# A change to a kernel

A Trainium2 kernel in raw Bass. Each change is traced through the code before it is run; then its result is given, and at the end why.

## The inputs

From the reference program:

~~~python
D_MODEL = 1024
BATCH = 1
SEQ = 512
DEPTH = 1
DEC_BATCH = 8
DEC_SEQ = 1
PAST_LEN = 4096
PAGE_SIZE = 128
MIX_WIDTH = D_MODEL
POOL_WIDTH = MIX_WIDTH // 2
POOL_WINDOWS = (2, 4, 8, 16)
POOL_GROUPS = len(POOL_WINDOWS)
POOL_GROUP_DIM = POOL_WIDTH // POOL_GROUPS
POOL_BUF = max(POOL_WINDOWS) - 1
SSD_WIDTH = MIX_WIDTH - POOL_WIDTH
SSD_HEAD_DIM = 64
SSD_HEADS = SSD_WIDTH // SSD_HEAD_DIM
SSD_GROUPS = 2
SSD_STATE = 64
SSD_CONV = 4
SSD_CHUNK = 128
SSD_BC = SSD_GROUPS * SSD_STATE
CONV_DIM = SSD_WIDTH + 2 * SSD_BC
IN_DIM = POOL_WIDTH + SSD_WIDTH + CONV_DIM + SSD_HEADS
N_EXPERT_GROUPS = 4
EXPERTS_PER_GROUP = 8
EXPERT_TOP_K = 2
EXPERT_FF = 256
PLE_DIM = 256
EPS = 1e-6
kernel_name = 'hybrid_pool_ssd_hmoe_step'
~~~

The reference program's inputs, by name, type and shape:

~~~text
x_prompt: float32 [1, 512, 1024]
x_sample: float32 [8, 1, 1024]
p_prompt: float32 [1, 1, 512, 256]
p_sample: float32 [1, 8, 1, 256]
state_pool: float32 [1, 8, 15, 512]
state_conv: float32 [1, 8, 3, 768]
state_ssm: float32 [1, 8, 8, 64, 64]
norm_mix: float32 [1, 1024]
w_in: float32 [1, 1024, 1800]
pool_lin_w: float32 [1, 4, 128, 128]
pool_lin_b: float32 [1, 4, 128]
pool_scale: float32 [1, 512]
conv_w: float32 [1, 4, 768]
conv_b: float32 [1, 768]
dt_bias: float32 [1, 8]
a_log: float32 [1, 8]
d_skip: float32 [1, 8]
ssd_norm: float32 [1, 512]
w_out: float32 [1, 1024, 1024]
norm_ffn: float32 [1, 1024]
router_grp_w: float32 [1, 1024, 4]
router_grp_b: float32 [1, 4]
router_exp_w: float32 [1, 1024, 32]
router_exp_b: float32 [1, 32]
exp_w_gate: float32 [1, 4, 8, 1024, 256]
exp_w_up: float32 [1, 4, 8, 1024, 256]
exp_w_down: float32 [1, 4, 8, 256, 1024]
norm_ple: float32 [1, 1024]
ple_gate_w: float32 [1, 1024, 1024]
ple_gate_b: float32 [1, 1024]
ple_proj_w: float32 [1, 256, 1024]
norm_final: float32 [1024]
~~~

## The kernel

This version passes the check below. Parts that the changes do not touch are left out, as marked.

~~~python
import concourse.bass as bass
from concourse import mybir
from contextlib import ExitStack
F32 = mybir.dt.float32
BF16 = mybir.dt.bfloat16
I32 = mybir.dt.int32
U32 = mybir.dt.uint32
ALU = mybir.AluOpType
ACT = mybir.ActivationFunctionType
AX = mybir.AxisListType
P = 128
D = 1024
KT = D // P
SEQ, NS = 512, 8
TOK = SEQ + NS
HALF = TOK // 2
NT = 5
ROWS = [128, 128, 128, 128, NS]
TAIL = [4, 0, 1, 2, 3]
ORDER = [0, 1, 4, 2, 3]
OUT_BANKS = [(2, 3), (0, 1), (2, 2), (0, 1), (2, 3)]
NL = 40
PP_BANKS = [0, 1, 2, 3, 0, 1, 2, 3, 1, 3]
EMPTY = 4096
# ... lines 25 to 31 left out
NE, FF, PLE = 32, 256, 256
S = 64
EXTRA = 2 * TOK // S
NB = NE + EXTRA
U = 4
NBT = NB + 2 * U
NP_ = NBT // 2
MAIN = NE // 2
NBX = NBT - NE
HEAD = 24
HP = HEAD // 2
# ... lines 43 to 45 left out
    return (b + 4) % NGU if b < HEAD else (b - HEAD) % U
def dn_slot(b):
    return b % NDN if b < HEAD else (b - HEAD) % U
# ... lines 49 to 54 stand in the diff
    0, 128, 256, 384, 512, 576, 640, 672, 736, 746, 748)
C_POWER = C_EPS + 1
NCONST = 760
DTP = 32
DTN = P + NS
def shape_constants(np):
# ... lines 61 to 72 left out
    c[:, C_IOTA:C_IOTA + S] = np.arange(S)
    for t in range(NT):
        for k in range(2):
            c[:, C_TOKID + 2 * t + k] = 2 * (t * P + i) + k - EMPTY
# ... lines 77 to 81 left out
def build(nc, a, o):
    ctx = ExitStack()
    with ctx:
        def sem(name):
            return ctx.enter_context(nc.semaphore(name))
# ... lines 87 to 99 left out
        R_x = region(NT * D)
# ... lines 101 to 107 left out
        R_row = region(2 * D)
        R_tb = region(2 * D)
        R_g = region(2 * D)
# ... lines 111 to 114 left out
        R_d3 = region(2 * D)
        R_pos = region(2 * NT * S + 2 * NT * NBX)
        R_actT = region(4 * S)
        mem = ctx.enter_context(nc.sbuf_tensor("mem", [P, top[0]], F32))
        def at(off, *shape, rows=P):
            n = 1
            for s in shape:
                n *= s
            view = mem[0:rows, off:off + n]
            if len(shape) == 2:
                view = view.rearrange("p (a b) -> p a b", b=shape[1])
            if len(shape) == 3:
                view = view.rearrange("p (a b c) -> p a b c", b=shape[1], c=shape[2])
            return view
        const = at(R_const, NCONST)
        ident = const[:, C_ID:C_ID + P]
        ones = const[:, C_ONES:C_ONES + P]
        eps = const[:, C_EPS:C_EPS + 1]
        h1 = at(R_x, NT, D)
# ... lines 134 to 141 left out
        dn = [at(r, 2, D) for r in (R_dn, R_dn + DN, R_samp + 1024, R_d3, R_aT + GU)]
        assert R_row - R_xc >= 2 * GU and R_xc - R_aT >= GU + DN
        w_out = at(R_gu + 2 * GU, KT, D)
        aT = at(R_aT, KT, TOK)
        mixT = aT
        xbc = at(R_xbc, XT, SEQ + TAPS - 1)
        zs = at(R_z, 4, TOK)
        v = at(R_v, NG, BUF + TOK)
# ... lines 150 to 155 stand in the diff
        fin = at(R_g + 1568, 4, NST)
        stage_c = at(R_gu + 6400, CONV, rows=11)
        stage_v = at(R_gu + 7168, PW, rows=23)
# ... lines 159 to 176 left out
        win = [at(R_g + i * 528, 528) for i in range(2)]
        acsT, dtT, RL = tri[:, 0:P], tri[:, P:2 * P], tri[:, 2 * P:3 * P]
        dx = tri[:, 3 * P:3 * P + 4 * (2 * NS + 1)].rearrange("p (t b) -> p t b", b=2 * NS + 1)
        pp = [at(R_dn + t * D, D) for t in range(4)] + [at(R_d3, D)]
        w_pp = at(R_aT, 2, D)
        pT = at(R_aT + 2 * D, 2, TOK)
        w_ple = at(R_xc, KT, D)
        bfin = at(R_samp + 1024, D)
        bple = at(R_samp + 2048, D)
        uTr = at(R_tb, 2, KT * P)
        uT = at(R_tb, 2, KT * P)
        posh = at(R_pos, 2 * NT, S)
        blkx = at(R_pos + 2 * NT * S, 2 * NT, NBX)
        G = at(R_g, 2, D)
        sg = mem[S:2 * S, R_act:R_act + 2 * FF].rearrange("p (a b) -> p a b", b=FF)
        act_tok = mem[S:2 * S, R_dt:R_dt + 2 * FF].rearrange("p (a b) -> p a b", b=FF)
        actT = at(R_actT, 2, 2 * S)
        ysb = at(R_row, 2, D)
        Yg = at(R_gu, 2 * NT, D)
        yout = at(R_gu + 2 * NT * D, NT, D)
# ... lines 197 to 207 left out
        rstd = small(24)
# ... lines 209 to 223 left out
        g_ffn = vec[:, V_GFN:V_GFN + KT]
        ss0 = small(NT)
        wgt = small(NT, 2)
# ... lines 227 to 238 left out
        L = rout(NT, NL)
        gmax = rout(NT, 8)
        gidx = rout(NT, 8).bitcast(U32)
        m4 = rout(NT, 4)
        ex4 = rout(NT, 4)
        es = rout(NT, 8)
        ev = rout(NT, 8)
        eidx = rout(NT, 8).bitcast(U32)
        gf = rout(NT)
        gw = rout(NT)
        eid = rout(NT, 2)
        e21 = rout(NT)
        rk = rout(NT, 2)
        rq = rout(NT, 2)
        rr = rout(NT, 2)
        ovt = rout(NT, 2)
        cmp0 = rout(NT, 2)
        ohs = rout(NT * 16).bitcast(BF16)
        bef = rout(P // 2).bitcast(BF16)
# ... lines 258 to 263 left out
        oh = rout(NT, 2 * NE, base=ro2)
        tmp = rout(NT, 2 * NE, base=ro2)
        assert ro2[0] <= R_dt + 2 * TOK
        int_w = ctx.enter_context(nc.sbuf_tensor("int_w", [P, NE], I32))
        rank_i = int_w[:, 0:2 * NT].rearrange("p (t k) -> p t k", k=2)
        out_all = ctx.enter_context(nc.sbuf_tensor("out_all", [P, NP_], I32))
        idx_all = ctx.enter_context(nc.sbuf_tensor("idx_all", [P, NP_], I32))
# ... lines 271 to 274 left out
        PS = [ctx.enter_context(nc.psum_tensor(f"PS{i}", [P, 512], F32)) for i in range(8)]
        u_dram = nc.dram_tensor("u_rows", (TOK, D), F32).ap()
        y_dram = nc.dram_tensor("choice_rows", (2 * TOK, D), F32).ap()
# ... lines 278 to 319 left out
        own_dve = sem("own_dve")
        own_pool = sem("own_pool")
        s_M_ready = sem("s_M_ready")
        s_T_done = sem("s_T_done")
        s_Y_done = sem("s_Y_done")
# ... lines 325 to 330 stand in the diff
        s_tab_ready = sem("s_tab_ready")
        s_aT_ready = sem("s_aT_ready")
        s_xg_ready = sem("s_xg_ready")
# ... lines 334 to 340 left out
        s_cnt_taken = sem("s_cnt_taken")
# ... lines 342 to 370 left out
        s_lg_out = sem("s_lg_out")
# ... lines 372 to 376 left out
        s_outp_out = sem("s_outp_out")
# ... lines 378 to 382 left out
        s_rt_a = sem("s_rt_a")
        s_rt_b = sem("s_rt_b")
# ... lines 385 to 392 left out
        s_uT_ready = sem("s_uT_ready")
# ... lines 394 to 411 left out
        g_full = [sem(f"g_full{i}") for i in range(2)]
        y_written = [sem(f"y_written{i}") for i in range(2)]
        u_stored = [sem(f"u_stored{i}") for i in range(2)]
# ... lines 415 to 417 left out
        def _(sp):
# ... lines 419 to 422 left out
            sp.dma_start(const, a["consts"]).then_inc(ld_const, 16)
            for t in range(NT):
                src = a["x_prompt"][0, t * P:(t + 1) * P, :] if t < 4 else a["x_sample"][:, 0, :]
                sp.dma_start(h1[0:ROWS[t], t, :], src).then_inc(ld_x[t], 16)
# ... lines 427 to 433 left out
            def load_gate_up(slot, src_e):
                sp.dma_start(gu[slot][:, 0:KT, :], a["exp_w_gate"][src_e].rearrange("a (p k) f -> p (a k) f", p=P)
                             ).then_inc(w_full[slot], 16)
                sp.dma_start(gu[slot][:, KT:2 * KT, :], a["exp_w_up"][src_e].rearrange("a (p k) f -> p (a k) f", p=P)
                             ).then_inc(w_full[slot], 16)
            def load_down(slot, src_e):
                sp.dma_start(dn[slot], a["exp_w_down"][src_e].rearrange("a (k p) n -> p (a k) n", p=P)
                             ).then_inc(d_full[slot], 16)
# ... lines 442 to 503 left out
            sp.dma_start(bfin, a["norm_final"].unsqueeze(0).to_broadcast((P, D))).then_inc(ld_bias, 16)
            sp.dma_start(bple, a["ple_gate_b"].to_broadcast((P, D))).then_inc(ld_bias, 16)
            for q in range(2):
                sp.wait_ge(y_written[q], m * 16 + (HP // 2 + 1) * 16)
# ... lines 508 to 529 left out
        def _(pe):
# ... lines 531 to 572 left out
            for half in range(2):
                pe.wait_ge(ld_wa[half], 16)
# ... lines 575 to 728 left out
            def out_product(i, h, k):
                return pe.matmul(PS[OUT_BANKS[i][h]][:, :], mix_col(k, ORDER[i]), w_out[:, k, h * 512:(h + 1) * 512],
# ... lines 731 to 736 left out
            def sample_product(bank, col, w, ks=range(KT)):
                for k in ks:
                    for q in range(4):
                        ins = pe.matmul(bank[32 * q:32 * q + NS, 0:D // 4], col(k, 4), w[:, k, q * (D // 4):(q + 1) * (D // 4)],
# ... lines 741 to 761 left out
            def out_samples():
                pe.wait_ge(s_outp_out, 2)
                sample_product(PS[OUT_BANKS[2][0]], mix_col, w_out).then_inc(s_outp_done, 2)
            def h_rows(i, half):
                t = ORDER[i]
                R = ROWS[t]
                pe.wait_ge(s_outp_out, 2 * i + half + 1)
                if i >= 1:
                    pe.wait_ge(s_uTr_out, 2 * i - 1 + half)
                for q in range(4):
                    k = 4 * half + q
                    ins = transpose(PS[4 + half][:, q * P:q * P + R], h1[0:R, t, k * P:(k + 1) * P], R)
                ins.then_inc(s_uTr_done, 1)
            def route(i):
                R = ROWS[ORDER[i]]
                if i == 0:
                    pe.wait_ge(s_outp_out, 4)
                    pe.wait_ge(ld_rt, 48)
                else:
                    pe.wait_ge(s_lg_out, i)
# ... lines 782 to 787 left out
            def count(i):
                pe.wait_ge(s_oh_ready, i + 1)
                if i >= 1:
                    pe.wait_ge(s_pos_ready, i)
                for j in range(i + 1):
                    ins = pe.matmul(PS[7][:, i * NE:(i + 1) * NE], bef if j == i else oneb, ohs[:, j * NE:(j + 1) * NE],
                                    start=(j == 0), stop=(j == i))
                ins.then_inc(s_cnt_done, 1)
# ... lines 796 to 800 left out
            def fill_slots(i):
                pe.wait_ge(s_pos_ready, i + 1)
                for k in range(2):
                    j = 2 * ORDER[i] + k
                    choice = oh[:, ORDER[i], k * NE:(k + 1) * NE].rearrange("p (b q) -> p q b", q=2)
                    for q in range(2):
                        ins = pe.matmul(PS[1][q * S:(q + 1) * S, 0:MAIN], posh[:, j, :], choice[:, q, :],
                                        start=(i == 0 and k == 0), stop=(i == NT - 1 and k == 1))
                if i == NT - 1:
                    ins.then_inc(s_tab_done, 1)
            def fill_extra_slots():
                pe.wait_ge(s_slot_ready, 1)
                for j in range(2 * NT):
                    for q in range(2):
                        ins = pe.matmul(PS[3][q * S:(q + 1) * S, MAIN:NP_], posh[:, j, :],
# ... lines 816 to 821 stand in the diff
                if j == 0:
                    pe.wait_ge(ld_p, 32)
                if j >= 4:
# ... lines 825 to 840 left out
            pe.wait_ge(s_outp_out, 4)
# ... lines 842 to 845 left out
            count(0)
            out_half(3, 1, 0, KT)
            route(2)
            count(1)
            pe.wait_ge(s_outp_out, 6)
# ... lines 851 to 853 left out
            count(2)
            out_half(4, 1, 0, 2)
            route(3)
            h_rows(4, 0)
# ... lines 858 to 869 stand in the diff
                    k = 4 * half + q
                    ins = transpose(PS[6 + half][:, q * P:(q + 1) * P], G[:, slot, :].rearrange("s (p k) -> s k p", k=KT)[:, k, :], P)
                ins.then_inc(s_T_done, 1)
            def gate_up(slot, s):
                for k in range(KT):
                    rows_k = uT[:, s // 2, k * P + (s % 2) * S:k * P + (s % 2) * S + S]
                    pe.matmul(PS[0][0:S, 0:FF], rows_k, gu[slot][:, k, :], start=(k == 0), stop=(k == KT - 1))
                    ins = pe.matmul(PS[1][S:2 * S, 0:FF], rows_k, gu[slot][:, KT + k, :], start=(k == 0), stop=(k == KT - 1))
                ins.then_inc(s_up_done, 1)
            def act_rows(s):
                for f in range(2):
                    ins = pe.transpose(PS[2][:, f * S:(f + 1) * S], act_tok[:, s % 2, f * P:(f + 1) * P], ident[S:2 * S, S:2 * S])
                ins.then_inc(s_actT_done, 1)
            def act_rows_looped(s):
                for f in range(2):
                    ins = pe.matmul(PS[2][:, f * S:(f + 1) * S], act_tok[:, s % 2, f * P:(f + 1) * P], ident[S:2 * S, S:2 * S],
                                    start=True, stop=True)
                ins.then_inc(s_actT_done, 1)
            def down(slot, s):
                for f in range(2):
                    for h in range(2):
# ... lines 891 to 902 stand in the diff
                pe.wait_ge(w_full[gu_slot(b)], 32 * (b // NGU + 1))
                gate_up(gu_slot(b), b % 4)
                if b >= 1:
                    pe.wait_ge(s_actT_ready, b)
                    pe.wait_ge(d_full[dn_slot(b - 1)], 16 * ((b - 1) // NDN + 1))
# ... lines 908 to 916 stand in the diff
            n = pe.value_load(nloop[0:1, 0:1], min_val=(NE - HEAD) // U, max_val=(NB - HEAD) // U)
            with pe.Fori(0, n) as i:
                for s in range(U):
                    if s % 2 == 0:
                        pe.wait_ge(s_uT_ready, i * U + (HEAD + s + 2))
                    pe.wait_ge(w_full[s], i * 32 + 32 * (LOOP_GU[s] + 1))
                    gate_up(s, s)
                    pe.wait_ge(s_actT_ready, i * U + (HEAD + s))
                    pe.wait_ge(d_full[(s - 1) % U], i * 16 + 16 * (LOOP_DN[(s - 1) % U] + (s >= 1)))
# ... lines 926 to 932 stand in the diff
            pe.wait_ge(s_actT_ready, n * U + HEAD)
            pe.wait_ge(d_full[3], n * 16 + 16 * LOOP_DN[3])
            pe.wait_ge(s_ysb_free, n * U + (HEAD - 1))
            down(3, 3)
            def h2_rows(i):
                t = TAIL[i]
                R = ROWS[t]
                for half in range(2):
                    pe.wait_ge(s_f_h2, 2 * i + half + 1)
                    if i >= 1:
                        pe.wait_ge(s_f_vT, 2 * i - 1 + half)
                    for q in range(4):
                        k = 4 * half + q
                        ins = transpose(PS[6 + half][:, q * P:q * P + R], h1[0:R, t, k * P:(k + 1) * P], R)
# ... lines 947 to 980 left out
        def _(act):
            step = Steps(act, own_act)
            A = act.activation
            act.dma_start(vec, a["vec"]).then_inc(ld_vec, 16)
            root_d = 1.0 / D ** 0.5
            act.wait_ge(ld_const, 16)
            for t in range(NT):
                act.wait_ge(ld_x[t], 16)
                A(junk[0:ROWS[t], :], h1[0:ROWS[t], t, :], ACT.Square, scale=root_d,
                  accum_out=ss[0:ROWS[t], t:t + 1]).then_inc(s_squares, 1)
# ... lines 991 to 995 left out
            act.dma_start(rbias, a["rb"].to_broadcast((P, NL))).then_inc(ld_rt, 16)
            def out(j):
# ... lines 998 to 1005 left out
                elif kind == "dt":
# ... lines 1007 to 1014 left out
            def tap(i, m):
# ... lines 1016 to 1019 left out
                A(xc[:, m, 0:SEQ], xbc[:, m, 0:SEQ], ACT.Identity, bias=vec[:, V_CB + m:V_CB + m + 1],
                  scale=vec[:, V_CW + m:V_CW + m + 1]).then_inc(s_tap, 1)
# ... lines 1022 to 1080 left out
            def pool_scale(g):
                act.wait_ge(s_pool_done, g + 1)
                for h in range(2):
                    ins = A(v[:, g, BUF + h * HALF:BUF + (h + 1) * HALF], PS[4 + 2 * (g % 2) + h][:, 0:HALF], ACT.Identity,
                            bias=pbs[:, g:g + 1], scale=vec[:, V_PS + g:V_PS + g + 1])
                ins.then_inc(s_mixP_ready, 1)
            def square_y(t):
                act.wait_ge(s_gated, t + 1)
                A(zs[:, t, 0:SEQ], y[:, t, :], ACT.Square)
                A(zs[:, t, SEQ:TOK], ys[:, t, :], ACT.Square).then_inc(s_sq_out, 1)
# ... lines 1091 to 1102 left out
            for g in range(2):
                act.wait_ge(s_gn_done, g + 1)
                for h in range(2):
                    A(rsg[:, g, h * HALF:(h + 1) * HALF], PS[4 + 2 * g + h][:, 0:HALF], ACT.Ln,
                      bias=eps, scale=1.0 / (2 * P)).then_inc(s_gn_ln, 1)
            act.wait_ge(s_gn_ln, 4)
            for g in range(2):
                A(rsg[:, g, :], rsg[:, g, :], ACT.Exp, scale=-0.5).then_inc(s_gn_out, 1)
            act.wait_ge(st_fin, 16)
            def half_square(i, h):
# ... lines 1113 to 1119 stand in the diff
                    step(A(ss0[0:R, i:i + 1], ss[0:R, 5 + 2 * i:6 + 2 * i], ACT.Identity, bias=eps[0:R, :]))
                else:
                    squares.then_inc(s_squares, 1)
                    act.wait_ge(s_squares, NT + i + 1)
            def store_row(i):
                t = ORDER[i]
                R = ROWS[t]
                act.wait_ge(s_rstd_u, i + 1)
                if i >= 2:
                    act.wait_ge(u_stored[i % 2], 16 * (i // 2))
                A(row[0:R, i % 2, :], h1[0:R, t, :], ACT.Copy, scale=rstd[0:R, 5 + t:6 + t]).then_inc(s_u_ready, 1)
                act.wait_ge(s_u_ready, i + 1)
                act.dma_start(u_dram[t * P:t * P + R, :], row[0:R, i % 2, :]).then_inc(u_stored[i % 2], 16)
# ... lines 1133 to 1139 left out
            act.wait_ge(s_rt_a, 1)
            step(A(ex4, ex4, ACT.Exp))
            A(e21, e21, ACT.Exp).then_inc(s_rt_b, 1)
            def silu_gate(s):
                A(sg[:, s % 2, :], PS[0][0:S, 0:FF], ACT.Silu).then_inc(s_sg_ready, 1)
            def take_y(s):
                rows = slice((s % 2) * S, (s % 2) * S + S)
                A(ysb[rows, s // 2, 0:512], PS[4][0:S, :], ACT.Copy)
                A(ysb[rows, s // 2, 512:1024], PS[5][S:2 * S, :], ACT.Copy).then_inc(s_ysb_free, 1)
            for b in range(HEAD):
                act.wait_ge(s_up_done, b + 1)
                silu_gate(b)
                if b >= 1:
                    act.wait_ge(s_Y_ready, b)
                    if b % 2 and b >= 5:
                        act.wait_ge(y_written[(b // 2) % 2], 16 * (b // 4))
                    take_y((b - 1) % 4)
            act.wait_ge(s_rt_ready, 1)
            n = act.value_load(nloop[0:1, 0:1], min_val=(NE - HEAD) // U, max_val=(NB - HEAD) // U)
            with act.Fori(0, n) as i:
                for s in range(U):
# ... lines 1161 to 1163 left out
                    if s % 2:
                        act.wait_ge(y_written[s // 2], i * 16 + 16 * (HP // 2))
# ... lines 1166 to 1168 left out
            def pp_out(j):
                t, h = TAIL[j // 2], j % 2
                R = ROWS[t]
                act.wait_ge(s_pp_done, j + 1)
                A(pp[t][0:R, h * 512:(h + 1) * 512], PS[PP_BANKS[j]][0:R, :], ACT.Copy).then_inc(s_pp_out, 1)
            def norm_h2(i):
                t = TAIL[i]
                R = ROWS[t]
                for h in range(2):
                    hh = slice(h * 512, (h + 1) * 512)
                    act.wait_ge(s_f_h2, 2 * i + h + 1)
                    squares = A(yout[0:R, t, hh], h1[0:R, t, hh], ACT.Square, scale=root_d, accum_out=t_sq[0:R, i, h:h + 1])
                    if h == 0:
                        step(squares)
                        step(A(t_part[0:R, i:i + 1], t_sq[0:R, i, 0:1], ACT.Identity, bias=eps[0:R, :]))
                squares.then_inc(s_squares, 1)
            def pieces(i):
                return [(0, 512), (512, 1024)] if i < NT - 1 else [(0, 512), (512, 768), (768, 1024)]
            def sigmoid(i, j):
                t = TAIL[i]
                lo, hi = pieces(i)[j]
                gate = Yg[0:ROWS[t], 2 * t, lo:hi]
                act.wait_ge(s_f_gb, 2 * i + j + 1)
                A(gate, gate, ACT.Sigmoid).then_inc(s_f_sig, 1)
            def square_h3(i, j):
                t = TAIL[i]
                R = ROWS[t]
                lo, hi = pieces(i)[j]
                act.wait_ge(s_f_h3, 2 * i + j + 1)
                squares = A(Yg[0:R, 2 * t + 1, lo:hi], h1[0:R, t, lo:hi], ACT.Square, scale=root_d,
                            accum_out=f_sq[0:R, i, j:j + 1])
                if j < len(pieces(i)) - 1:
                    step(squares)
                    step(A(f_part[0:R, i, j:j + 1], f_sq[0:R, i, j:j + 1], ACT.Identity,
                           bias=f_part[0:R, i, j - 1:j] if j else eps[0:R, :]))
                else:
                    squares.then_inc(s_f_sq3, 1)
# ... lines 1206 to 1232 left out
            A(yout[:, t, 0:512], yout[:, t, 0:512], ACT.Copy, scale=rstd[:, 15 + t:16 + t]).then_inc(s_f_ya, 1)
        @block.gpsimd
        def _(pool):
# ... lines 1236 to 1242 left out
            def inverse_root(R, dst, mean, part, ready):
                step(pool.tensor_tensor(mean, mean, part, ALU.add))
                pool.tensor_tensor(rstd[0:R, dst:dst + 1], mean, const[0:R, C_POWER:C_POWER + 1], ALU.pow).then_inc(ready, 1)
            for t in range(NT):
                R = ROWS[t]
# ... lines 1248 to 1254 left out
            def pool_group(g):
# ... lines 1256 to 1267 left out
                pool.tensor_tensor(first, first, const[:, C_INV + 16 * g:C_INV + 16 * g + 16], ALU.mult)
# ... lines 1269 to 1271 left out
                pool.tensor_tensor(vs[:, g, :], vsum[:, g, :], vs[:, g, :], ALU.subtract)
                step(pool.tensor_tensor(v[:, g, BUF:BUF + SEQ], src[:, BUF:BUF + SEQ], v[:, g, BUF:BUF + SEQ], ALU.subtract))
# ... lines 1274 to 1277 left out
            def sample_state(t):
# ... lines 1279 to 1282 left out
                step(pool.tensor_tensor(bn(hs[:, t]), bn(hs[:, t]), dx[:, t, 0:NS].unsqueeze(2).to_broadcast((P, NS, NST)), ALU.mult))
                step(pool.tensor_tensor(bn(stmp[:, 0]), bn(BC[:, t // 2]), xdts[:, t, :].unsqueeze(2).to_broadcast((P, NS, NST)), ALU.mult))
# ... lines 1285 to 1295 left out
            sample_state(3)
            pool.wait_ge(st_fin, 16)
            for i in range(NT):
# ... lines 1299 to 1305 stand in the diff
            def idle_step(before):
                pool.wait_ge(s_idle, before)
                pool.tensor_tensor(idle[:, 0:1], idle[:, 1:2], idle[:, 2:3], ALU.add).then_inc(s_idle, 1)
            pool.tensor_tensor(idle[:, 0:1], idle[:, 1:2], idle[:, 2:3], ALU.add).then_inc(s_idle, 1)
            def gather(q, idx):
                pool.indirect_dma_start(G[:, q, :], None, u_dram, bass.IndirectOffsetOnAxis(ap=idx, axis=0),
                                        bounds_check=TOK - 1, oob_is_err=False).then_inc(g_full[q], 16)
# ... lines 1313 to 1326 stand in the diff
            with pool.Fori(0, n) as i:
                for q in range(2):
                    pool.wait_ge(s_ysb_free, i * U + (HEAD + 2 * q))
                    idle_step(i * 12 + (6 * q + 1))
                    pool.tensor_copy(out_i[q][:, :], out_all[:, bass.ds(i * 2 + (HP - 1 + q), 1)]).then_inc(s_idle, 1)
# ... lines 1332 to 1338 stand in the diff
                    gather((q + 1) % 2, idx_i[q][:, 0:1])
            pool.wait_ge(s_ysb_free, n * U + HEAD)
            idle_step(n * 12 + 1)
            pool.tensor_copy(out_i[0][:, :], out_all[:, bass.ds(n * 2 + (HP - 1), 1)]).then_inc(s_idle, 1)
            idle_step(n * 12 + 3)
            scatter(1, out_i[0][:, 0:1])
            for i in range(NT):
                R = ROWS[TAIL[i]]
                pool.wait_ge(s_squares, 2 * NT + i + 1)
                inverse_root(R, 10 + TAIL[i], t_sq[0:R, i, 1:2], t_part[0:R, i:i + 1], s_f_rstd)
            for i in range(NT):
                R = ROWS[TAIL[i]]
# ... lines 1351 to 1354 left out
        def _(dve):
            step = Steps(dve, own_dve)
            tt, ts, stt = dve.tensor_tensor, dve.tensor_scalar, dve.scalar_tensor_tensor
            def last(ins, signal, count):
                ins.then_inc(signal, 1)
                dve.wait_ge(signal, count)
            def tiles(bank, n=4):
                return bank.rearrange("p (c l) -> p c l", l=bank.shape[1] // n)
            def gains(col, k, n, m):
                return vec[:, col + k:col + k + n].unsqueeze(2).to_broadcast((P, n, m))
            dve.wait_ge(ld_vec, 16)
            for k in range(KT):
                if k % 4 == 0:
                    dve.wait_ge(ld_xT[k // 4], 16)
                ts(xg[k // 4][:, k % 4, :], xg[k // 4][:, k % 4, :], vec[:, V_MIX + k:V_MIX + k + 1], None, ALU.mult).then_inc(s_xg_ready, 1)
            dve.wait_ge(ld_const, 16)
            for t in range(NT):
                R = ROWS[t]
                dve.wait_ge(s_rstd_x, t + 1)
                ts(rdiag[0:R, t, 0:R], ident[0:R, 0:R], rstd[0:R, t:t + 1], None, ALU.mult).then_inc(s_rdiag_ready, 1)
# ... lines 1375 to 1385 left out
            def conv(i, m):
                dve.wait_ge(s_tap, i + 1)
                acc = xc[:, m, 0:SEQ]
                for k in range(1, TAPS):
                    col = V_CW + k * XT + m
                    ins = stt(acc, xbc[:, m, k:k + SEQ], vec[:, col:col + 1], acc, ALU.mult, ALU.add)
# ... lines 1392 to 1407 left out
            stt(neg, raw, -1.0, raw, ALU.mult, ALU.min).then_inc(s_dt_dve, 1)
            conv(2, 0)
            dve.wait_ge(s_dt_act, 2)
            last(ts(u, e, 1.0, None, ALU.add), s_dt_dve, 2)
            step(stt(neg, u, -1.0, e, ALU.add, ALU.subtract))
# ... lines 1413 to 1421 left out
            ts(ldiag, ident, acs[:, P - 1:P], None, ALU.mult).then_inc(s_acs_ready, 1)
# ... lines 1423 to 1425 left out
            tt(te, RL, acsT, ALU.subtract).then_inc(s_tri_out, 1)
# ... lines 1427 to 1465 left out
            for kind in range(2):
                tt(stmp[:, kind, :].rearrange("p (b n) -> p b n", n=NST),
                   xc[:, 4 + kind, SEQ:TOK].unsqueeze(2).to_broadcast((P, NS, NST)), i2, ALU.mult).then_inc(s_sdiag, 1)
# ... lines 1469 to 1491 left out
            for t in range(4):
                dve.wait_ge(s_Y_done, t + 1)
                stt(y[:, t, :], xc[:, t, 0:SEQ], dx[:, t, NS:NS + 1], PS[4 + t][:, :], ALU.mult, ALU.add).then_inc(s_yp_out, 1)
# ... lines 1495 to 1498 left out
            for t in range(4):
                step(stt(ys[:, t, :], xc[:, t, SEQ:TOK], dx[:, t, NS:NS + 1], ys[:, t, :], ALU.mult, ALU.add))
# ... lines 1501 to 1504 left out
            for t in range(4):
                dve.wait_ge(s_gn_out, t // 2 + 1)
                wn = vec[:, V_SN + t:V_SN + t + 1]
                stt(mixT[:, 4 + t, 0:SEQ], y[:, t, :], wn, rsg[:, t // 2, 0:SEQ], ALU.mult, ALU.mult)
                stt(mixT[:, 4 + t, SEQ:TOK], ys[:, t, :], wn, rsg[:, t // 2, SEQ:TOK], ALU.mult, ALU.mult).then_inc(s_mix_ready, 1)
            def residual(i, h):
                t = ORDER[i]
                R = ROWS[t]
                dve.wait_ge(s_outp_done, 2 * i + h + 1)
                if t < 4:
                    hh = slice(h * 512, (h + 1) * 512)
                    ins = tt(h1[0:R, t, hh], PS[OUT_BANKS[i][h]][:, :], h1[0:R, t, hh], ALU.add)
                else:
                    for q in range(2 * h, 2 * h + 2):
                        qq = slice(q * (D // 4), (q + 1) * (D // 4))
                        ins = tt(h1[0:R, t, qq], PS[OUT_BANKS[i][h]][32 * q:32 * q + NS, 0:D // 4], h1[0:R, t, qq], ALU.add)
                ins.then_inc(s_outp_out, 1)
            def take_rows(bank, slot, R, half, gain_col, signal):
                tt(uTr[:, slot, :].rearrange("p (k c) -> p k c", c=P)[:, 4 * half:4 * half + 4, 0:R],
                   tiles(bank[:, :])[:, :, 0:R], gains(gain_col, 4 * half, 4, R), ALU.mult).then_inc(signal, 1)
            def take_h(i, half):
                if i >= 2:
                    dve.wait_ge(s_lg_done, i - 1)
                dve.wait_ge(s_uTr_done, 2 * i + half + 1)
                take_rows(PS[4 + half], i % 2, ROWS[ORDER[i]], half, V_FFN, s_uTr_out)
            iota = const[:, C_IOTA:C_IOTA + NE]
            iota_s = const[:, C_IOTA:C_IOTA + S]
            def take_logits(i):
                t = ORDER[i]
                R = ROWS[t]
                dve.wait_ge(s_rstd_u, i + 1)
                dve.wait_ge(s_lg_done, i + 1)
                last(stt(L[0:R, t, :], PS[6][0:R, i * NL:(i + 1) * NL], rstd[0:R, 5 + t:6 + t], rbias[0:R, :], ALU.mult, ALU.add), s_lg_out, i + 1)
            def choose(i):
                t = ORDER[i]
                R = ROWS[t]
                step(dve.max(gmax[:, t, :], L[:, t, 0:8]))
                step(dve.max_index(gidx[:, t, :], gmax[:, t, :], L[:, t, 0:8]))
                step(dve.tensor_copy(gf[:, t:t + 1], gidx[:, t, 0:1]))
                step(ts(m4[:, t, :], iota[:, 0:4], gf[:, t:t + 1], None, ALU.is_equal))
                t48 = tmp[:, t, 0:NE].rearrange("p (g e) -> p g e", g=4)
                step(tt(t48, L[:, t, 8:NL].rearrange("p (g e) -> p g e", g=4),
                        m4[:, t, :].unsqueeze(2).to_broadcast((P, 4, 8)), ALU.mult))
                step(dve.tensor_reduce(es[:, t, :], t48.rearrange("p g e -> p e g"), AX.X, ALU.add))
                step(dve.max(ev[:, t, :], es[:, t, :]))
                step(dve.max_index(eidx[:, t, :], ev[:, t, :], es[:, t, :]))
                step(dve.tensor_copy(eid[:, t, :], eidx[:, t, 0:2]))
                step(stt(eid[:, t, :], gf[:, t:t + 1].to_broadcast((P, 2)), 8.0, eid[:, t, :], ALU.mult, ALU.add))
                step(tt(oh[0:R, t, :].rearrange("p (k e) -> p k e", e=NE), iota[0:R, :].unsqueeze(1).to_broadcast((R, 2, NE)),
                        eid[0:R, t, :].unsqueeze(2).to_broadcast((R, 2, NE)), ALU.is_equal))
                tt(ohs[:, i * NE:(i + 1) * NE], oh[:, t, 0:NE], oh[:, t, NE:2 * NE], ALU.add).then_inc(s_oh_ready, 1)
            def rank(i):
                t = ORDER[i]
                dve.wait_ge(s_cnt_done, i + 1)
                t2 = tmp[:, t, :].rearrange("p (k e) -> p k e", e=NE)
                step(tt(t2, oh[:, t, :].rearrange("p (k e) -> p k e", e=NE),
                        PS[7][:, i * NE:(i + 1) * NE].unsqueeze(1).to_broadcast((P, 2, NE)), ALU.mult))
                step(dve.tensor_reduce(rk[:, t, :], t2, AX.X, ALU.add))
                for k in range(2):
                    j = 2 * t + k
# ... lines 1565 to 1570 stand in the diff
            dve.memset(oh[:, 4, :], 0.0)
            dve.tensor_copy(bef, const[:, C_BEFORE:C_BEFORE + P])
            step(dve.tensor_copy(oneb, ones))
# ... lines 1574 to 1585 left out
            residual(3, 0)
            take_logits(1)
            take_h(2, 0)
# ... lines 1589 to 1616 stand in the diff
            last(ts(ovn, PS[7][:, NT * NE:(NT + 1) * NE], float(S - 1), None, ALU.add), s_cnt_taken, 1)
            step(dve.tensor_copy(int_w[:, :], ovn))
            step(ts(int_w[:, :], int_w[:, :], 6, None, ALU.arith_shift_right))
            step(dve.tensor_copy(ovn, int_w[:, :]))
            step(ts(ovn, ovn, -1.0, 0.0, ALU.add, ALU.max))
            step(dve.tensor_tensor_scan(ove, ones[:, 0:NE], ovn, 0.0, ALU.mult, ALU.add))
# ... lines 1623 to 1647 stand in the diff
                ts(idx_all[:, MAIN:NP_], out_all[:, MAIN:NP_], 1, None, ALU.arith_shift_right)
                t16 = tmp[0:1, :, :].rearrange("p t e -> p (t e)")
                for j in range(0, EXTRA, 8):
                    tj = t16[:, 0:8 * NE].rearrange("p (j e) -> p j e", e=NE)
                    step(tt(tj, ove[0:1, :].unsqueeze(1).to_broadcast((1, 8, NE)),
                            iota[0:1, j:j + 8].unsqueeze(2).to_broadcast((1, 8, NE)), ALU.is_le))
                    step(dve.tensor_reduce(rk.rearrange("p t k -> p (t k)")[0:1, 0:8], tj, AX.X, ALU.add))
                    step(ts(btab[:, NE + j:NE + j + 8], rk.rearrange("p t k -> p (t k)")[0:1, 0:8], float(NE - 1), None, ALU.min))
                step(dve.tensor_copy(btab[:, 0:NE], iota[0:1, :]))
                step(ts(rk[0:1, 0, :], ove[0:1, NE - 1:NE].to_broadcast((1, 2)), float(NE - HEAD + U - 1), None, ALU.add))
                step(dve.tensor_copy(nloop[:, :], rk[0:1, 0, :]))
# ... lines 1659 to 1681 stand in the diff
            with dve.Fori(0, n) as i:
                for s in range(U):
                    dve.wait_ge(s_sg_ready, i * U + (HEAD + s + 1))
                    gate_act(s)
                    dve.wait_ge(s_T_done, i * U + (HEAD + s + 3))
                    take_pair((s // 2 + 1) % 2, s % 2)
                    dve.wait_ge(s_actT_done, i * U + (HEAD + s + 1))
                    take_act(s)
            def combine(i):
                t = TAIL[i]
                R = ROWS[t]
                dve.wait_ge(yg_full[t], 16)
                for h in range(2):
                    hh = slice(h * 512, (h + 1) * 512)
                    half = h1[0:R, t, hh]
                    step(stt(half, Yg[0:R, 2 * t, hh], wgt[0:R, t, 0:1], half, ALU.mult, ALU.add))
                    stt(half, Yg[0:R, 2 * t + 1, hh], wgt[0:R, t, 1:2], half, ALU.mult, ALU.add).then_inc(s_f_h2, 1)
            def take_h2_rows(i):
                if i >= 2:
                    dve.wait_ge(s_f_g, 2 * (i - 1))
                for half in range(2):
                    dve.wait_ge(s_f_T, 2 * i + half + 1)
                    take_rows(PS[6 + half], i % 2, ROWS[TAIL[i]], half, V_PLE, s_f_vT)
            pieces = [(0, 512), (512, 768), (768, 1024)]
            def gate_sum(i, j):
                t = TAIL[i]
                R = ROWS[t]
                scale = rstd[0:R, 10 + t:11 + t]
# ... lines 1710 to 1712 left out
                if t < 4:
                    ins = stt(Yg[:, 2 * t, lo:hi], PS[2 * (i % 2) + j if j < 2 else 4][:, 0:hi - lo], scale, bple[:, lo:hi], ALU.mult, ALU.add)
                else:
                    for q in range(2 * j, 2 * j + 2):
                        qq = slice(q * (D // 4), (q + 1) * (D // 4))
                        ins = stt(Yg[0:NS, 2 * t, qq], PS[0][32 * q:32 * q + NS, 0:D // 4], scale, bple[0:NS, qq], ALU.mult, ALU.add)
                ins.then_inc(s_f_gb, 1)
            def apply_gate(i, j):
                t = TAIL[i]
                R = ROWS[t]
# ... lines 1723 to 1726 left out
                last(tt(h1[0:R, t, lo:hi], h1[0:R, t, lo:hi], gate, ALU.add), s_f_h3, 2 * i + j + 1)
            def finish(i):
                t = TAIL[i]
                R = ROWS[t]
                dve.wait_ge(s_f_r2, i + 1)
                stt(yout[0:R, t, :], h1[0:R, t, :], rstd[0:R, 15 + t:16 + t], bfin[0:R, :], ALU.mult, ALU.mult).then_inc(s_f_y, 1)
# ... lines 1733 to 1773 left out
            ts(yout[:, t, 512:1024], yout[:, t, 512:1024], rstd[:, 15 + t:16 + t], None, ALU.mult).then_inc(s_f_y, 1)
# ... lines 1775 to 1821 left out
~~~

## The check

Each version is built for the chip and then run in the instruction-level simulator with its race detector on. The run must end, and the outputs must be finite and agree with the reference within bounds. A version can fail by a data race, a semaphore race, a deadlock, NaN or inf, wrong values, a read of memory that it has not written, or a refusal by the build. The simulator fills memory that was never written with NaN and refuses most reads of bytes that still belong to an earlier tile.

## Change 1, to the kernel above

~~~diff
--- before.py
+++ after.py
@@ -49,6 +49,8 @@
 LOOP_GU = [sum(gu_slot(b) == s for b in range(HEAD)) for s in range(U)]
 LOOP_DN = [sum(dn_slot(b) == s for b in range(HEAD)) for s in range(U)]
 GU = KT * 2 * FF
+def gathers(p):
+    return 16 * ((p + 1) // 2)
 DN = 2 * D
 V_MIX, V_PB, V_PS, V_CW, V_CB, V_SN, V_FFN, V_PLE, V_GFN, NV = 0, 8, 12, 16, 40, 46, 50, 58, 66, 74
 C_ID, C_CAUSAL, C_BEFORE, C_ONES, C_I2, C_INV, C_POOLSEL, C_IOTA, C_TOKID, C_EPS, C_HEAD = (
@@ -150,6 +152,10 @@
         xc = at(R_xc, XT, TOK)
         row = at(R_row, 2, D)
         junk = at(R_g, D)
+        junk_h = at(R_g + D, D)
+        sel = at(R_g, NT, 2 * S)
+        selk = at(R_g + NT * 2 * S, 2, 2, S)
+        hit = at(R_g + (NT + 2) * 2 * S, 2, S)
         spool = at(R_act, PW, rows=NS * BUF)
         sconv = at(R_dt, CONV, rows=NS * (TAPS - 1))
         w_lin = at(R_g + 1056, NG, P)
@@ -325,6 +331,7 @@
         s_Y_ready = sem("s_Y_ready")
         s_ys_out = sem("s_ys_out")
         s_slot_ready = sem("s_slot_ready")
+        s_sel_ready = sem("s_sel_ready")
         s_pos_ready = sem("s_pos_ready")
         s_rstd_u = sem("s_rstd_u")
         s_tab_done = sem("s_tab_done")
@@ -816,6 +823,21 @@
                                         blkx[:, j, :].rearrange("p (b q) -> p q b", q=2)[:, q, :],
                                         start=(j == 0), stop=(j == 2 * NT - 1))
                 ins.then_inc(s_tab_done, 1)
+            SEL = [PS[0], PS[2]]
+            def first_pair_zero():
+                pe.wait_ge(s_outp_out, 9)
+                for half in range(2):
+                    pe.matmul(SEL[half][:, :], bef[:, 0:1].to_broadcast((P, P)), const[:, 0:256].bitcast(BF16),
+                              start=True, stop=False)
+            def first_pair(i, half):
+                R = ROWS[ORDER[i]]
+                pe.wait_ge(s_sel_ready, i + 1)
+                for q in range(4):
+                    ins = pe.matmul(SEL[half][:, q * P:(q + 1) * P],
+                                    h1[0:R, ORDER[i], :].rearrange("s (p k) -> s k p", k=KT)[:, 4 * half + q, :], sel[0:R, i, :],
+                                    start=False, stop=(i == NT - 1 and q == 3))
+                if i == NT - 1:
+                    ins.then_inc(s_T_done, 1)
             def pleproj(j):
                 t, h = TAIL[j // 2], j % 2
                 R = ROWS[t]
@@ -858,12 +880,19 @@
             out_half(4, 1, 2, 6)
             count(3)
             out_half(4, 1, 6, KT)
+            first_pair_zero()
+            first_pair(0, 0)
             h_rows(4, 1)
             route(4)
-            for i in range(NT - 1):
+            first_pair(0, 1)
+            first_pair(1, 0)
+            first_pair(1, 1)
+            count(4)
+            for i in (2, 3, 4):
+                first_pair(i, 0)
+                first_pair(i, 1)
+            for i in range(NT):
                 fill_slots(i)
-            count(4)
-            fill_slots(4)
             count_all()
             def pair_rows(slot, half):
                 for q in range(4):
@@ -891,12 +920,6 @@
                         ins = pe.matmul(PS[4 + h][h * S:(h + 1) * S, :], actT[:, s % 2, f * S:(f + 1) * S],
                                         dn[slot][:, f, h * 512:(h + 1) * 512], start=(f == 0), stop=(f == 1))
                 ins.then_inc(s_Y_ready, 1)
-            pe.wait_ge(g_full[0], 16)
-            pe.wait_ge(s_lg_out, NT)
-            pair_rows(0, 0)
-            pe.wait_ge(s_cnt_taken, 1)
-            pair_rows(0, 1)
-            fill_extra_slots()
             for b in range(HEAD):
                 if b % 2 == 0:
                     pe.wait_ge(s_uT_ready, b + 2)
@@ -908,9 +931,17 @@
                     if b >= 2:
                         pe.wait_ge(s_ysb_free, b - 1)
                     down(dn_slot(b - 1), (b - 1) % 2)
-                if b % 2 == 0:
-                    pe.wait_ge(g_full[(b // 2 + 1) % 2], 16 * ((b // 2 + 1) // 2 + 1))
-                pair_rows((b // 2 + 1) % 2, b % 2)
+                if b == 1:
+                    pe.wait_ge(g_full[1], 16)
+                    pe.wait_ge(s_lg_out, NT)
+                    pe.wait_ge(s_cnt_taken, 1)
+                    pair_rows(1, 0)
+                    pair_rows(1, 1)
+                    fill_extra_slots()
+                elif b >= 2:
+                    if b % 2 == 0:
+                        pe.wait_ge(g_full[(b // 2 + 1) % 2], gathers(b // 2 + 1))
+                    pair_rows((b // 2 + 1) % 2, b % 2)
                 pe.wait_ge(s_act_ready, b + 1)
                 act_rows(b)
             pe.wait_ge(s_rt_ready, 1)
@@ -926,7 +957,7 @@
                     pe.wait_ge(s_ysb_free, i * U + (HEAD + s - 1))
                     down((s - 1) % U, (s - 1) % 2)
                     if s % 2 == 0:
-                        pe.wait_ge(g_full[(s // 2 + 1) % 2], i * 16 + 16 * ((HP + s // 2 + 1) // 2 + 1))
+                        pe.wait_ge(g_full[(s // 2 + 1) % 2], i * 16 + gathers(HP + s // 2 + 1))
                     pair_rows((s // 2 + 1) % 2, s % 2)
                     pe.wait_ge(s_act_ready, i * U + (HEAD + s + 1))
                     act_rows_looped(s)
@@ -1113,7 +1144,7 @@
                 t = ORDER[i]
                 R = ROWS[t]
                 act.wait_ge(s_outp_out, 2 * i + h + 1)
-                squares = A(junk[0:R, h * 512:(h + 1) * 512], h1[0:R, t, h * 512:(h + 1) * 512], ACT.Square, scale=root_d,
+                squares = A(junk_h[0:R, h * 512:(h + 1) * 512], h1[0:R, t, h * 512:(h + 1) * 512], ACT.Square, scale=root_d,
                             accum_out=ss[0:R, 5 + 2 * i + h:6 + 2 * i + h])
                 if h == 0:
                     step(squares)
@@ -1299,7 +1330,7 @@
                 R = ROWS[ORDER[i]]
                 pool.wait_ge(s_squares, NT + i + 1)
                 inverse_root(R, 5 + ORDER[i], ss[0:R, 6 + 2 * i:7 + 2 * i], ss0[0:R, i:i + 1], s_rstd_u)
-            step(pool.memset(G, 0.0))
+            step(pool.memset(G[:, 1, :], 0.0))
             pool.wait_ge(s_tab_ready, 1)
             pool.wait_ge(u_stored[0], 48)
             pool.wait_ge(u_stored[1], 32)
@@ -1313,14 +1344,16 @@
             def scatter(q, idx):
                 pool.indirect_dma_start(y_dram, bass.IndirectOffsetOnAxis(ap=idx, axis=0), ysb[:, q, :], None,
                                         bounds_check=2 * TOK - 1, oob_is_err=False).then_inc(y_written[q], 16)
-            for p in range(2):
-                gather(p, idx_all[:, p:p + 1])
+            gather(1, idx_all[:, 1:2])
             for p in range(HP + 1):
                 if p >= 2:
                     pool.wait_ge(s_ysb_free, 2 * p - 2)
                     scatter(p % 2, out_all[:, p - 2:p - 1])
                 pool.wait_ge(s_T_done, 2 * p + 2)
-                pool.wait_ge(g_full[p % 2], 16 * (p // 2 + 1))
+                if p == 0:
+                    step(pool.memset(G[:, 0, :], 0.0))
+                else:
+                    pool.wait_ge(g_full[p % 2], gathers(p))
                 gather(p % 2, idx_all[:, p + 2:p + 3])
             pool.wait_ge(s_rt_ready, 1)
             n = pool.value_load(nloop[0:1, 0:1], min_val=(NE - HEAD) // U, max_val=(NB - HEAD) // U)
@@ -1332,7 +1365,7 @@
                     idle_step(i * 12 + (6 * q + 3))
                     scatter((q + 1) % 2, out_i[q][:, 0:1])
                     pool.wait_ge(s_T_done, i * U + (HEAD + 2 + 2 * q + 2))
-                    pool.wait_ge(g_full[(q + 1) % 2], i * 16 + 16 * ((HP + 1 + q) // 2 + 1))
+                    pool.wait_ge(g_full[(q + 1) % 2], i * 16 + gathers(HP + 1 + q))
                     idle_step(i * 12 + (6 * q + 4))
                     pool.tensor_copy(idx_i[q][:, :], idx_all[:, bass.ds(i * 2 + (HP + 3 + q), 1)]).then_inc(s_idle, 1)
                     idle_step(i * 12 + (6 * q + 6))
@@ -1565,6 +1598,16 @@
                     ins = ts(posh[:, j, :], iota_s, rk[:, t, k:k + 1], const[:, C_TOKID + j:C_TOKID + j + 1],
                              ALU.is_equal, ALU.mult)
                 ins.then_inc(s_pos_ready, 1)
+            def first_pair_rows(i):
+                t = ORDER[i]
+                R = ROWS[t]
+                step(tt(hit[0:R], iota_s[0:R, :].unsqueeze(1).to_broadcast((R, 2, S)),
+                        rk[0:R, t, :].unsqueeze(2).to_broadcast((R, 2, S)), ALU.is_equal))
+                for k in range(2):
+                    ins = stt(selk[0:R, k], hit[0:R, k].unsqueeze(1).to_broadcast((R, 2, S)), rstd[0:R, 5 + t:6 + t],
+                              oh[0:R, t, k * NE:k * NE + 2].unsqueeze(2).to_broadcast((R, 2, S)), ALU.mult, ALU.mult)
+                step(ins)
+                tt(sel[0:R, i, :].rearrange("p (q s) -> p q s", s=S), selk[0:R, 0], selk[0:R, 1], ALU.add).then_inc(s_sel_ready, 1)
             residual(0, 0)
             dve.wait_ge(st_hs, 64)
             dve.memset(L, 0.0)
@@ -1589,28 +1632,39 @@
             take_h(2, 1)
             choose(1)
             rank(0)
+            first_pair_rows(0)
             residual(3, 1)
             take_logits(2)
             choose(2)
             rank(1)
+            first_pair_rows(1)
             residual(4, 0)
             take_h(3, 0)
             take_h(3, 1)
             rank(2)
+            first_pair_rows(2)
             take_logits(3)
             take_h(4, 0)
             choose(3)
             rank(3)
+            first_pair_rows(3)
             residual(4, 1)
             take_h(4, 1)
             take_logits(4)
             choose(4)
             rank(4)
+            first_pair_rows(4)
+            step(tt(ex4, L[:, :, 0:4], gmax[:, :, 0:1].to_broadcast((P, NT, 4)), ALU.subtract))
+            tt(e21, ev[:, :, 1], ev[:, :, 0], ALU.subtract).then_inc(s_rt_a, 1)
+            def take_rows_of(bank, slot, half):
+                tt(uT[:, slot, half * 512:half * 512 + 512].rearrange("p (k c) -> p k c", c=P), tiles(bank[:, :]),
+                   g_ffn[:, 4 * half:4 * half + 4].unsqueeze(2).to_broadcast((P, 4, P)), ALU.mult).then_inc(s_uT_ready, 1)
+            for half in range(2):
+                dve.wait_ge(s_T_done, half + 1)
+                take_rows_of(PS[2 * half], 0, half)
             dve.wait_ge(s_tab_done, 1)
             step(ts(out_all[:, 0:MAIN], PS[1][:, 0:MAIN], float(EMPTY), None, ALU.add))
             ts(idx_all[:, 0:MAIN], out_all[:, 0:MAIN], 1, None, ALU.arith_shift_right).then_inc(s_tab_ready, 1)
-            step(tt(ex4, L[:, :, 0:4], gmax[:, :, 0:1].to_broadcast((P, NT, 4)), ALU.subtract))
-            tt(e21, ev[:, :, 1], ev[:, :, 0], ALU.subtract).then_inc(s_rt_a, 1)
             oh4 = oh.rearrange("p t (k e) -> p (t k) e", e=NE)
             tm4 = tmp.rearrange("p t (k e) -> p (t k) e", e=NE)
             dve.wait_ge(s_cnt_done, NT + 1)
@@ -1623,25 +1677,26 @@
             step(tt(ovb, ove, ovn, ALU.subtract))
             step(tt(tm4, oh4, ovb.unsqueeze(1).to_broadcast((P, 2 * NT, NE)), ALU.mult))
             step(dve.tensor_reduce(ovt.rearrange("p t k -> p (t k)"), tm4, AX.X, ALU.add))
-            step(dve.tensor_copy(rank_i, rk))
-            step(ts(rank_i, rank_i, 6, None, ALU.arith_shift_right))
-            step(dve.tensor_copy(rq, rank_i))
-            step(stt(rr, rq, -float(S), rk, ALU.mult, ALU.add))
-            step(ts(cmp0, rq, 0.5, None, ALU.is_gt))
-            step(tt(ovt, ovt, rq, ALU.add))
-            step(tt(ovt, ovt, cmp0, ALU.mult))
-            step(ts(ovt, ovt, -1.0, None, ALU.add))
-            tt(posh, iota_s.unsqueeze(1).to_broadcast((P, 2 * NT, S)),
-               rr.rearrange("p t k -> p (t k)").unsqueeze(2).to_broadcast((P, 2 * NT, S)), ALU.is_equal)
-            step(tt(blkx, iota_s[:, 0:NBX].unsqueeze(1).to_broadcast((P, 2 * NT, NBX)),
-                    ovt.rearrange("p t k -> p (t k)").unsqueeze(2).to_broadcast((P, 2 * NT, NBX)), ALU.is_equal))
-            tt(blkx, blkx, const[:, C_TOKID:C_TOKID + 2 * NT].unsqueeze(2).to_broadcast((P, 2 * NT, NBX)), ALU.mult
-               ).then_inc(s_slot_ready, 1)
-            dve.wait_ge(s_rt_b, 1)
-            step(dve.tensor_reduce(gw, ex4, AX.X, ALU.add))
-            step(stt(gw, e21, 1.0, gw, ALU.add, ALU.mult))
-            step(dve.reciprocal(wgt[:, :, 0], gw))
-            step(tt(wgt[:, :, 1], wgt[:, :, 0], e21, ALU.mult))
+            def extra_choices():
+                step(dve.tensor_copy(rank_i, rk))
+                step(ts(rank_i, rank_i, 6, None, ALU.arith_shift_right))
+                step(dve.tensor_copy(rq, rank_i))
+                step(stt(rr, rq, -float(S), rk, ALU.mult, ALU.add))
+                step(ts(cmp0, rq, 0.5, None, ALU.is_gt))
+                step(tt(ovt, ovt, rq, ALU.add))
+                step(tt(ovt, ovt, cmp0, ALU.mult))
+                step(ts(ovt, ovt, -1.0, None, ALU.add))
+                tt(posh, iota_s.unsqueeze(1).to_broadcast((P, 2 * NT, S)),
+                   rr.rearrange("p t k -> p (t k)").unsqueeze(2).to_broadcast((P, 2 * NT, S)), ALU.is_equal)
+                step(tt(blkx, iota_s[:, 0:NBX].unsqueeze(1).to_broadcast((P, 2 * NT, NBX)),
+                        ovt.rearrange("p t k -> p (t k)").unsqueeze(2).to_broadcast((P, 2 * NT, NBX)), ALU.is_equal))
+                tt(blkx, blkx, const[:, C_TOKID:C_TOKID + 2 * NT].unsqueeze(2).to_broadcast((P, 2 * NT, NBX)), ALU.mult
+                   ).then_inc(s_slot_ready, 1)
+                dve.wait_ge(s_rt_b, 1)
+                step(dve.tensor_reduce(gw, ex4, AX.X, ALU.add))
+                step(stt(gw, e21, 1.0, gw, ALU.add, ALU.mult))
+                step(dve.reciprocal(wgt[:, :, 0], gw))
+                step(tt(wgt[:, :, 1], wgt[:, :, 0], e21, ALU.mult))
             def extra_blocks():
                 dve.wait_ge(s_tab_done, 2)
                 step(ts(out_all[:, MAIN:NP_], PS[3][:, MAIN:NP_], float(EMPTY), None, ALU.add))
@@ -1659,23 +1714,23 @@
                 step(ts(nloop[:, :], nloop[:, :], 2, None, ALU.arith_shift_right))
                 ts(nloop[:, 1:2], nloop[:, 1:2], -1, None, ALU.add).then_inc(s_rt_ready, 1)
             def take_pair(slot, half):
-                tt(uT[:, slot, half * 512:half * 512 + 512].rearrange("p (k c) -> p k c", c=P), tiles(PS[6 + half][:, :]),
-                   g_ffn[:, 4 * half:4 * half + 4].unsqueeze(2).to_broadcast((P, 4, P)), ALU.mult).then_inc(s_uT_ready, 1)
+                take_rows_of(PS[6 + half], slot, half)
             def gate_act(s):
                 tt(act_tok[:, s % 2, :], PS[1][S:2 * S, 0:FF], sg[:, s % 2, :], ALU.mult).then_inc(s_act_ready, 1)
             def take_act(s):
                 dve.tensor_copy(actT[:, s % 2, :], PS[2][:, 0:2 * S]).then_inc(s_actT_ready, 1)
-            for half in range(2):
-                dve.wait_ge(s_T_done, half + 1)
-                take_pair(0, half)
             for b in range(HEAD):
                 dve.wait_ge(s_sg_ready, b + 1)
                 gate_act(b)
-                dve.wait_ge(s_T_done, b + 3)
-                take_pair((b // 2 + 1) % 2, b % 2)
+                if b == 0:
+                    extra_choices()
+                else:
+                    for n in (range(2) if b == 1 else range(b % 2, b % 2 + 1)):
+                        dve.wait_ge(s_T_done, 2 * (b // 2) + 3 + n)
+                        take_pair((b // 2 + 1) % 2, n)
                 dve.wait_ge(s_actT_done, b + 1)
                 take_act(b)
-                if b == 0:
+                if b == 1:
                     extra_blocks()
             dve.wait_ge(s_rt_ready, 1)
             n = dve.value_load(nloop[0:1, 0:1], min_val=(NE - HEAD) // U, max_val=(NB - HEAD) // U)
~~~

### Trace

1. Hunks, in order.
- `gathers(p)`: per-slot gather count.
- New views in R_g: `junk_h` (1024..2047), `sel` (0..639), `selk` (640..895), `hit` (896..1023).
- New semaphore `s_sel_ready`.
- PE: `first_pair_zero` and `first_pair` write PS[0] and PS[2].
- PE order: first_pair calls come in, count(4) comes before all fill_slots.
- PE: the block of g_full[0], s_lg_out, s_cnt_taken and pair_rows(0,·) before the HEAD loop is gone. Pair 1 and the extra slots move to b==1.
- PE loop: the g_full target uses `gathers`.
- ACT: squares go to junk_h.
- Pool: memset of G slot 1 only, slot 0 after s_T_done 2. Pair 0 is no longer gathered.
- DVE: `first_pair_rows`. The uT slot 0 takes move before the table read of PS[1]. `extra_choices` moves into b==0, pair 1 takes and `extra_blocks` into b==1.

2. Does `gathers` match the gathers issued? Slot 1 gets pairs 1, 3, 5 and slot 0 gets pairs 2, 4, 6. gathers(1)=16, gathers(2)=16, gathers(3)=32, gathers(12)=96 (six pairs, 2 to 12), gathers(13)=112 (seven, 1 to 13). In the loop PE s=0 asks 112+16i on slot 1. Pool q=1 asks gathers(14)=112 on slot 0, with pairs 2 to 14 gathered. The counts agree.

3. R_g reuse. `sel`, `selk` and `hit` end at exactly 1024, so they alias G slot 0 only. `junk_h` aliases G slot 1, w_lin and fin. ACT waits `st_fin` and `s_outp_out` before writing it, and the output products need every mix row. Pool memsets slot 1 after all five `s_squares` waits. Slot 0 is memset after `s_T_done` 2, which follows every read of `sel`. These orders hold.

4. Is the zeroing legal and zero? Ranks start at 0, so `bef` column 0 (rows before row 0) is all zero. The moving operand is 256 fp32 words read as 512 bf16, giving a full 2 KiB bank. The filling of the causal block is left out. With start=True every has_written bit of the bank is set after zeros are written, so later start=False matmuls add, as the Trainium skill's PSUM page states. Bank freedom: PS[0] was last used by out product 3 (count 7), PS[2] by out product 4 half 0 (count 9). `pe.wait_ge(s_outp_out, 9)` covers both.

5. Is pair 0 the right matrix? out[p, n] = sum over s of h1[s, 8p+k]·sel[s, n], with sel = hit·rstd·oh for experts 0 and 1. The column is q·64+rank, as fill_slots places it, and empty slots stay 0. rstd for tile i was awaited in take_logits(i), which stands before each first_pair_rows(i). `step` separates hit, selk and sel. Values agree with the old transpose.

6. Signals to DVE. first_pair(4,0) and (4,1) give s_T_done 1 and 2. The two takes give s_uT_ready 2. uT slot 0 aliases uTr slot 0, whose last reader route(4) was awaited through `s_lg_done`. b=1 waits s_T_done 3 and 4 and brings uT to 4, b=2 waits 5, b=3 waits 6. PE at b=2 needs uT 4, at b=4 needs 6. No cycle: PE b=1 needs s_actT_ready 1, and DVE reaches it after extra_choices, whose `s_rt_b` depends on s_rt_a, sent earlier.

7. Waits that left with the removed block. `pe.wait_ge(g_full[0], 16)` stood before any gate_up. That gather followed Pool's `wait_ge(s_tab_ready, 1)`, which follows DVE's `ts(out_all[:, 0:MAIN], PS[1][:, 0:MAIN], ...)`. The old uT_ready 2 also came after this read in the DVE queue. So at least two chains protected PS[1].

8. What protects it now? DVE issues take_rows_of(PS[0]), take_rows_of(PS[2]) (uT_ready becomes 2), then `dve.wait_ge(s_tab_done, 1)`, then reads PS[1], columns 0..15, all partitions. PE issues the fill_slots, count_all, then at b=0 `pe.wait_ge(s_uT_ready, 2)`, `pe.wait_ge(w_full[...], 32)` and gate_up(gu_slot(0), 0). That writes `PS[1][S:2 * S, 0:FF]`, with start=True at k=0. It covers partitions 64..127 and columns 0..255, including the bytes DVE reads for experts' q=1 slots.

9. Could another line order them? uT_ready 2 precedes the read in DVE's queue, so it proves nothing. w_full comes from SP weight loads; SP's lines there are partly left out, and the printed lines show no dependence on the table. count_all's body is left out; its printed consumers only show that DVE waits s_cnt_done NT+1 after the PS[1] read. A wait inside it on s_tab_ready is not shown. The b==1 `g_full[1]` wait would carry the order, but gate_up(0) and gate_up(1) precede it.

10. How close in time? uT_ready 2 comes after two 512-column PSUM reads by DVE, by which time PE has probably finished the short fill_slots matmuls. PE's gate_up and DVE's table read are then released at almost the same moment, on one bank and the same two quadrants. The PSUM page calls a TensorE write and a VectorE read there at once a PSUM_COLLISION. Besides the collision, a late read would take gate products as token ids.

11. A second overlap. ACT's silu_gate(0) writes `sg` (partitions 64..127 of R_act) and gate_act(0) writes `act_tok` in R_dt, and both now precede extra_choices, which reads rk, ovt, ex4 and e21 from `rout` storage. The assert puts oh/tmp's end inside R_dt+2·TOK. The base of rout itself is left out, so this stays open.

12. Other banks. pair_rows(1,·) into PS[6] and PS[7] keeps its s_lg_out and s_cnt_taken waits. PS[0] and PS[2] are read before uT_ready 2, so gate_up's PS[0] and act_rows' PS[2] are safe. posh is rewritten after s_tab_done 1, which follows the fill_slots reads.

13. Weighing: counts, values and liveness hold. The unordered pair on PS[1], PE gate_up(0) against DVE's table read, has no closing printed line and exists on every schedule for a race detector. Forecast: a data race is reported, ahead of any wrong value it may cause.

Verdict before the run: it fails with a data race (chance of passing: 7 in 100).

### Result

The version failed with a data race.

~~~text
PsumBankConflict: PSUM bank conflict (core 0): DVE READ(PS1) and the earlier PE WRITE(PS1) both use PSUM bank 1, partitions 64-95, and nothing orders them: the earlier instruction is PE instruction #738 and engine DVE is only synchronized with PE instructions through #725.
Prior Instruction I-1342 :  PE Matmult out=[dt.float32@PS1_set+32768:[[512, 64], [1, 256]]] in=[dt.float32@mem_set+35480:[[55968, 128], [1, 256]], dt.float32@mem_set+43392:[[55968, 128], [1, 64]]] start_tensor_calc=False stop_tensor_calc=False tile_size=(128, 64) tile_position=(0, 64) 
Current Instruction I-4061 : DVE TensorScalarPtr wait:S[s_tab_done]>=1 out=[dt.int32@out_all_set:[[28, 128], [1, 16]]] in=[dt.float32@PS1_set:[[512, 128], [1, 16]], 4096] op0=AluOpType.add reverse0=False op1=AluOpType.bypass reverse1=False apply_transpose=False is_tensor_scalar_addr=False is_scalar_tensor_tensor=False is_tensor_tensor_scan=False negate_second_output=False  update:S[own_dve]++1
~~~

## Trying a fix

Steps 7 to 10 found it: PE #738 is `gate_up` writing PS1, I-4061 the table read; DVE knows PE only through #725. PE must await `s_tab_ready`. For step 11's overlap, `gate_up(1)` is made to await `s_actT_ready` 1, in case `silu_gate(1)` overwrites `rout` storage during `extra_choices`.

~~~diff
--- before.py
+++ after.py
@@ -924,4 +924,8 @@
                 if b % 2 == 0:
                     pe.wait_ge(s_uT_ready, b + 2)
+                if b == 0:
+                    pe.wait_ge(s_tab_ready, 1)
+                if b == 1:
+                    pe.wait_ge(s_actT_ready, 1)
                 pe.wait_ge(w_full[gu_slot(b)], 32 * (b // NGU + 1))
                 gate_up(gu_slot(b), b % 4)
~~~

`s_tab_ready` follows the stepped PS1 read, and DVE reaches it with only `s_tab_done` 1, already issued by PE, so no cycle arises. `s_actT_ready` 1 needs only `act_rows(0)` and `s_rt_b`, both sent earlier. No count moves. The remaining risk is the left-out base of `rout`: `silu_gate(0)` or `gate_act(0)` may touch values that `extra_choices` still reads. Chance of passing: 80 in 100.

The patched version failed with a data race.

~~~text
RaceCondition: Single-core race (core 0)
WRITE(mem) without proper synchronization with prior op READ(mem) that updates u_stored0 to 48, but this WRITE only waited on u_stored0 >= 32. The prior op is SDMA packets on HWDGE queue of Activation (qActDynamicHW) engines 0,1,2,3,4,5,6,7,8,9,10,11,12,13,14,15 (#10 on engine 0).
Prior Instruction I-2737 : ACT DMACopy wait:S[s_u_ready]>=5 out=[dt.float32@u_rows_set+393216:[[1024, 128], [1, 1024]]] in=[dt.float32@mem_set+40960:[[55968, 128], [1, 1024]]] queue=qActDynamicHW mode=Copy oob_is_err=True cce_op=AluOpType.bypass single_packet=False ant_dge_precooked=True  update:S[u_stored0]+=16
Current Instruction I-2747 : ACT Activation wait:S[s_Y_ready]>=1 out=[dt.float32@mem_set+40960:[[55968, 64], [1, 512]]] in=[dt.float32@PS4_set:[[512, 64], [1, 512]], 0, 1, 0] func=ActivationFunctionType.Copy 
~~~

### A second try, on top of the first

The PS1 conflict is gone; a fault it hid now shows. ACT I-2737, the fifth `store_row` (`ORDER[4]` is 3, DRAM offset 393216), brings `u_stored0` to 48 while reading `row` slot 0. I-2747 is `take_y(0)` writing `ysb` at the same 40960; ACT had awaited only 32, in `store_row(4)`. Before change 1, Pool's `pool.wait_ge(u_stored[0], 48)` preceded the gather, and PE's `pe.wait_ge(g_full[0], 16)` preceded the first `down`. Removing that PE wait, together with moving the `g_full[1]` wait from `b == 0` to `b == 1` behind the first `down`, set it off. A repair must put 48 before `take_y(0)`; ACT's own wait delays nothing else. Slot 1 is first written by `take_y(2)`, after `s_Y_ready` 3, and PE's `g_full[1]` wait at `b == 1` precedes that `down`, so it stays ordered.

~~~diff
--- before.py
+++ after.py
@@ -1187,4 +1187,6 @@
                 if b >= 1:
                     act.wait_ge(s_Y_ready, b)
+                    if b == 1:
+                        act.wait_ge(u_stored[0], 48)
                     if b % 2 and b >= 5:
                         act.wait_ge(y_written[(b // 2) % 2], 16 * (b // 4))
~~~

Three stores use `u_stored[0]`, 16 each, so 48 is exact and proves all reads of `row` slot 0 landed. They are issued before the expert loop, so no deadlock arises, and no count changes. The run passed `gate_act(0)`, `silu_gate(1)` and `extra_choices` without a report. A further order lost with the old `g_full[0]` wait, in left-out SP lines or later blocks, is the remaining risk. Chance of passing: 86 in 100.

The patched version passed the check.

The run confirms both mends together, on the simulator, not on a chip; the `s_actT_ready` hunk rests on a guess at left-out `rout` lines and was not tested alone. It gives up overlap of `gate_up(1)` with `extra_choices`. A table in `PS[3]` would also part the PS1 pair. "only `s_tab_done` 1" is false: `s_T_done` 2 comes first. "needs only" omits `s_sg_ready` 1 and `s_cnt_done`. "delays nothing else" is false: ACT's later work queues behind.

## Why change 1 failed

Before the change, Pool's waits on `s_tab_ready` and `u_stored` reached PE through the pair-0 gather. The Trainium skill's PSUM page decides the first fault: TensorE and VectorE in one bank and quadrant at once raise `PSUM_COLLISION`, and readers mostly get wrong data. Its DMA page decides the second: only the full completion count means that all of a store's data has landed; short of it the source may still be read. A chip can be harmed whenever either write lands before the read it should follow is done, not only when the two overlap in time (not run).

The trace in hindsight. The forecast was right. Steps 7 to 9 decided it: the lost chains, the overlap on partitions 64..127 and columns 0..15, and the fact that `s_uT_ready` 2 precedes the read. Step 7 follows the removed `g_full[0]` wait only to PS[1] and not to `u_stored`, so the `row`/`ysb` overlap was missed. Step 10's "gate products" is false: `gate_up` puts the gate products in `PS[0]`, and the up products go to `PS[1]`. Step 3 leaves out `junk` and `win`, which the printed views also place on the new views' words.

Step 9 rested on left-out SP and `count_all` lines, and the first message settles it: nothing orders the two accesses. Step 11 stayed open on the base of `rout`. The patched version keeps `silu_gate(0)` and `gate_act(0)` ahead of `extra_choices`, and the simulator found no conflict there; its added wait holds back `silu_gate(1)`, so that overlap was not tested. Step 5's rstd claim for tile 0 rests on left-out lines, as the call `take_logits(0)` is not printed.

To carry over. When a change drops a semaphore wait, list everything the wait ordered indirectly, here a PSUM bank's read and the DMA stores from a reused SBUF region. Then find a remaining order for each before its next conflicting access, or add one.
